# A change to a kernel

A Trainium2 kernel in raw Bass. Each change is traced through the code before it is run; then its result is given, and at the end why.

## The inputs

From the reference program:

~~~python
D_MODEL = 1024
BATCH = 1
SEQ = 256
DEPTH = 1
CTX_LEN = 256
GRID_W = 64
D_MIX = D_MODEL
RW_WIDTH = D_MIX // 2
RW_HEAD = 64
RW_HEADS = RW_WIDTH // RW_HEAD
DECAY_LORA = 64
AAA_LORA = 64
MLA_WIDTH = D_MIX - RW_WIDTH
MLA_HEADS = 8
QK_NOPE = 64
QK_ROPE = 32
QK_DIM = QK_NOPE + QK_ROPE
V_HEAD = MLA_WIDTH // MLA_HEADS
Q_LORA = 384
KV_LORA = 256
AXIS_DIM = QK_ROPE // 2
ROPE_THETA = 10000.0
Q_BLOCK = 128
NORM_EPS = 1e-6
LNX_EPS = 64e-5
ATTN_SCALE = QK_DIM ** -0.5
N_SHIFT = 3 * RW_WIDTH + 2 * DECAY_LORA + 2 * AAA_LORA
MLA_LAT = Q_LORA + KV_LORA + QK_ROPE
D_IN = N_SHIFT + RW_WIDTH + MLA_LAT + MLA_WIDTH
SPLITS = (N_SHIFT, N_SHIFT + RW_WIDTH, N_SHIFT + RW_WIDTH + MLA_LAT)
DEPTH_2 = 2
CHUNK = 64
N_META = 16
N_HEADS = 8
N_KV_HEADS = 2
HEAD_DIM = 128
KV_GROUP = N_HEADS // N_KV_HEADS
ATTN_WIDTH = N_HEADS * HEAD_DIM
IDX_HEADS = 8
IDX_DIM = 64
TOPK_MAX = 256
Q_BLOCK_2 = 64
RNN_WIDTH = D_MODEL
RNN_BLOCKS = 8
RNN_BLOCK_DIM = RNN_WIDTH // RNN_BLOCKS
def setup_inputs(seed=0):
    out = dict(first_inputs(seed))
    for name, value in second_inputs(seed + 1).items():
        if name != "x":
            out[name + "_2"] = value
    return out
def setup_inputs(seed=0):
    import zlib
    import numpy as np
    out = dict(_drawn_inputs(seed))
    spreads = {}
    factors = {'rw_w2': 7.85,
     'rw_a0': 3.393,
     'rw_kk': 3.256,
     'rw_ka': 3.158,
     'rw_lnx_g': 2.97,
     'rw_lnx_b': 4.525,
     'mla_q_norm_g': 8.0,
     'mla_kv_norm_g': 5.397,
     'mix_norm_g_2': 2.793,
     'q_norm_g_2': 8.0,
     'k_norm_g_2': 8.0,
     'rnn_ba_2': 8.0,
     'rnn_bx_2': 8.0,
     'conv_dw_b_2': 4.258,
     'conv_ln_g_2': 6.856,
     'conv_ln_b_2': 6.216,
     'ffn_norm_g_2': 4.344}
    for name, (base, spread) in spreads.items():
        noise = np.random.default_rng([zlib.crc32(name.encode()), seed]).standard_normal(out[name].shape)
        drawn = base * np.exp(spread * noise) if base else spread * noise
        out[name] = jnp.asarray(drawn.astype(out[name].dtype))
    for name, factor in factors.items():
        out[name] = (out[name] * factor).astype(out[name].dtype)
    return out
~~~

## The kernel

This version passes the check below. Parts that the changes do not touch are left out, as marked.

~~~python
from contextlib import ExitStack
import numpy as np
import concourse.bass as bass
from concourse import mybir
F32 = mybir.dt.float32
ALU = mybir.AluOpType
ACT = mybir.ActivationFunctionType
AX_X = mybir.AxisListType.X
P = 128
D = 1024
KD = D // P
TX = 256
T1 = 2 * TX
META = 16
# ... lines 15 to 17 left out
CH = 64
NCH = T1 // CH
# ... lines 20 to 74 left out
def place(spec, name):
    at = 0
# ... lines 77 to 81 left out
def over(ap, n):
    return ap.unsqueeze(1).broadcast_to((ap.shape[0], n, ap.shape[1]))
def along(ap, n):
    return ap.unsqueeze(2).broadcast_to((ap.shape[0], ap.shape[1], n))
def build(nc, x_h, const0_h, const1_h, const2_h, param1_h, param2_h, meta_h, w1_h, w2_h, out_h):
    with ExitStack() as ctx:
# ... lines 88 to 91 left out
        PS = ctx.enter_context(nc.psum_tensor("PS", [P, 8, 512], F32))
# ... lines 93 to 95 left out
        par = sb("par", [P, total(PARAM1)])
        par2 = sb("par2", [P, LAYERS, total(PARAM2)])
        H = sb("H", [P, KD, T2])
# ... lines 99 to 106 left out
        def cut(base, *shape):
            n = int(np.prod(shape))
            assert base + n <= ARENA, (base, n)
            return shaped(arena[:, base:base + n], *shape)
        def small(base, *shape):
            n = int(np.prod(shape))
            assert base + n <= 256, (base, n)
            return shaped(smalls[:, base:base + n], *shape)
        def const(buffer, spec, name, *shape):
# ... lines 116 to 125 stand in the diff
        restart = const(cst, CONST1, "restart")
        norm_g, ada_b = const(par, PARAM1, "norm_g"), const(par, PARAM1, "ada_b")
        c_in, mu = const(par, PARAM1, "c"), const(par, PARAM1, "mu", 2, 14)
        w0, a0 = const(par, PARAM1, "w0", 2, 4), const(par, PARAM1, "a0", 2, 4)
        kk_g, ka, rk = const(par, PARAM1, "kk"), const(par, PARAM1, "ka"), const(par, PARAM1, "rk")
        lnx_g, lnx_b = const(par, PARAM1, "lnx_g"), const(par, PARAM1, "lnx_b")
        mq_g, mkv_g, final_g = (const(par, PARAM1, n) for n in ("q_g", "kv_g", "final_g"))
# ... lines 133 to 143 left out
        BKF = cut(16640, 2, 4, NCH, 2, CH)
        low = cut(23808, 1024)
        FOLD = cst[:, total(CONST1) + 256:total(CONST1) + 288]
        SEL = FOLD[:, 0:2]
        SCW, ROWSG = shaped(cst[:, total(CONST1):total(CONST1) + 256], KD, 32), H[:, 4:8, META:T2]
# ... lines 149 to 156 left out
        SMS, SCAU = [cut(at, 3, 4, P) for at in (4096, 5632)], [cut(at, 2, TX) for at in (7168, 7680)]
        SCGE, STS = [cut(at, 2, TX) for at in (14080, 13568)], [cut(at, 4, TX) for at in (20736, 21760, 22784, 15616)]
        KR = USH[:, 0, :]
        TURNED = cut(37120, 512)
        LSQ, LSK = cut(28928, 3, TX), cut(29696, 2, T1)
        lent = ring[:, :, :].rearrange("p a b -> p (a b)")
# ... lines 163 to 171 stand in the diff
        AR, EX = [cut(at, 2, 4, 2, CH) for at in (14592, 37120, 10496)], cut(7936, 2, 4, CH)
        SC, MOD, G1 = small(0, KD, 2), small(16, 24, 2), small(64, KD, 2)
        C0, KA1, PC = small(80, 14), small(96, 4), small(100, 2, 4, NCH)
# ... lines 175 to 227 left out
        consts_in, consts1_in, params_in, x_in = (
            sem("consts_in"), sem("consts1_in"), sem("params_in"), sem("x_in"))
# ... lines 230 to 251 left out
        kk_sq, kk_sums, kk_var, kk_root = sem("kk_sq"), sem("kk_sums"), sem("kk_var"), sem("kk_root")
        pool_keys = sem("pool_keys")
        keys_ready, bon_in, bon_sums = sem("keys_ready"), sem("bon_in"), sem("bon_sums")
# ... lines 255 to 261 stand in the diff
        SCAN = [dict(zip(SCAN_COUNTS, zeroed[d * len(SCAN_COUNTS):])) for d in range(2)]
        SPENT = 2 * list(SCAN_COUNTS.values())
        pn_in, pn_mean, pn_sq, pn_var, pn_root, rw_ready = (
# ... lines 265 to 271 left out
        def halves(h):
            return slice(64 * h, 64 * h + 64)
        def by_chunk(ap):
            return ap.rearrange("p c (n t) -> p (c n) t", t=CH)
# ... lines 276 to 308 left out
        def keep_mla(act, j):
# ... lines 310 to 313 left out
            nc.scalar.activation(PTM[:, h % 2, :, P * t:P * t + P],
                                 PS[:, 6 + j % 2, :].rearrange("p (s q) -> p s q", s=4),
                                 ACT.Copy).then_inc(mpt_kept, 1)
        def mla_products(pe, h):
            pe.wait_ge(mpt_kept, 2 * h + 4)
            for j in range(2):
                if h:
                    pe.wait_ge(mo_kept, h - 1 + j)
                else:
                    pe.wait_ge(SCAN[j]["exps_made"], 1)
# ... lines 324 to 329 left out
        def mla_out(dve, h):
            dve.wait_ge(mo_made, h + 1)
            o = REST[halves(h % 2), 7 + h // 2, :]
            nc.vector.tensor_tensor(o, o, PS[halves(h % 2), h % 2, 0:TX], ALU.mult).then_inc(mo_kept, 1)
# ... lines 334 to 513 left out
        def sync_layers(sp):
# ... lines 515 to 526 left out
            for f in range(0, KD, 2):
                sp.wait_ge(L["h_added"], BASE[LAYERS - 1]["h_added"] + f + 2)
                sp.dma_start(out_h[:, f:f + 2, :], H[:, f:f + 2, META:T2]).then_inc(out_in, 16)
            sp.wait_ge(out_in, 16 * KD // 2)
        def tensor_layers(pe, l):
# ... lines 532 to 534 left out
            def sum_parts(src, bank, nw, done):
                mm(PS[:, bank, nw], ones, src[:, nw], start=True, stop=True).then_inc(done, 1)
# ... lines 537 to 566 left out
            def operands(j):
                src, halves_of = mix_source(j)
# ... lines 569 to 589 left out
            def plain(j, f, ks):
                w, src, nw = lslot(l, mix_slot(j), KD, 256), mix_source(j)[0], plain_tokens(l, j)
# ... lines 592 to 856 left out
        def scalar_layers(act, l):
# ... lines 858 to 861 left out
            def inverse_root(out, sums, n, done):
                a(out, sums, ACT.Ln, bias=EPSB, scale=1.0 / n)
                nc.scalar.drain()
                a(out, out, ACT.Exp, scale=-0.5).then_inc(done, 1)
            for k in range(KD if l else 0):
                act.wait_ge(L["h_added"], BASE[l - 1]["h_added"] + k + 1)
                a(GH[:, k, :], H[:, k, :], ACT.Identity, scale=q2l["mix_g"][:, k:k + 1]).then_inc(L["gained"], 1)
                a(SQ2[:, k, :], H[:, k, :], ACT.Square).then_inc(L["sq"], 1)
            a(L1, q2l["lam"], ACT.Abs)
            nc.scalar.drain()
# ... lines 872 to 883 left out
            for i in range(4):
                act.wait_ge(L["made"], B["made"] + i + 1)
                a(QIb[:, i, NQ], PS[:, i, NQ], ACT.Copy).then_inc(L["kept"], 1)
# ... lines 887 to 891 left out
            nc.scalar.drain()
# ... lines 893 to 901 left out
            def copy_a(j):
# ... lines 903 to 906 left out
                a(copies(j)[0][:, 0, 0:n], PS[:, 2 * (j % 2), 0:n], ACT.Copy).then_inc(L["copies"], 1)
            def copy_c(j):
                act.wait_ge(L["products"], B["products"] + PRODUCTS["c", j])
                n = width(j)
                a(copies(j)[0][:, 1, 0:n], PS[:, 2 * (j % 2), 0:n], ACT.Copy).then_inc(L["copies"], 1)
            def copy_g(j):
# ... lines 913 to 916 left out
                a(copies(j)[1][:, 0, 0:n], PS[:, 2 * (j % 2) + 1, n:2 * n], ACT.Copy).then_inc(L["copies"], 1)
            def copy_e(j):
                act.wait_ge(L["products"], B["products"] + PRODUCTS["e", j])
                n = width(j)
                a(copies(j)[1][:, 1, 0:n], PS[:, 2 * (j % 2), 0:n], ACT.Copy).then_inc(L["copies"], 1)
            def keep_d(j):
# ... lines 923 to 929 left out
                a(mix_to(l, j)[1], PS[:, 2 * (j % 2), 0:width(j)], ACT.Copy).then_inc(L["copies"], 1)
            def keep_plain(j, f):
# ... lines 932 to 935 left out
                a(plain_to(j, f)[:, nw], PS[:, 2 * (j % 2) + f, nw], ACT.Copy).then_inc(L["copies"], 1)
# ... lines 937 to 958 left out
            def open_gates(p):
                projected(act, l, CV_J[2 * p + 1])
                nc.scalar.drain()
                a(CVG[:, 2 * p:2 * p + 2, :], CVG[:, 2 * p:2 * p + 2, :], ACT.Sigmoid).then_inc(L["glu"], 1)
            def open_branch(to, j, done):
                projected(act, l, j - 1)
                nc.scalar.drain()
# ... lines 966 to 989 left out
            def keep_heads(r):
# ... lines 991 to 993 left out
                a(AT[:, 4 * g:4 * g + 4, first:first + rows], PS[:, 4, 0:4 * rows].rearrange("p (j q) -> p j q", j=4),
                  ACT.Copy).then_inc(L["o_kept"], 1)
# ... lines 996 to 1010 left out
            def gain(j, tiles=(0, 1)):
                for k in (2 * (j - WO_J) + f for f in tiles):
                    act.wait_ge(L["mixed"], B["mixed"] + k + 1)
                    a(GH[:, k, NQ], H[:, k, NQ], ACT.Identity, scale=q2l["ffn_g"][:, k:k + 1]).then_inc(L["gained"], 1)
                    a(SQ2[:, k, NQ], H[:, k, NQ], ACT.Square).then_inc(L["sq"], 1)
            for j in range(MIXES):
# ... lines 1017 to 1045 left out
                if j == 0:
                    nc.scalar.drain()
                    swap_halves(KSW, KIb, 32).then_inc(L["iswap2"], 1)
                if j == 1:
                    act.wait_ge(L["wi_made"], B["wi_made"] + 1)
                    a(WI.rearrange("p t h -> p (t h)"), PS[:, 4, 0:16], ACT.Copy).then_inc(L["wi_kept"], 1)
                if 2 <= j < 6:
                    rectify(j - 2)
                if j == 5:
                    projected(act, l, Q_J + 3)
                    nc.scalar.drain()
# ... lines 1057 to 1059 left out
                if j == 6:
                    projected(act, l, K_J)
                    nc.scalar.drain()
# ... lines 1063 to 1067 left out
                if j == 11:
                    nc.scalar.drain()
# ... lines 1070 to 1072 left out
                if j == V_J + 2:
                    for t, (_, rows) in enumerate(KT):
                        act.wait_ge(L["v_turned"], B["v_turned"] + t + 1)
                        a(Vb[0:rows, t, :], PS[0:rows, 4 + t, 0:256], ACT.Copy).then_inc(L["v_kept"], 1)
# ... lines 1077 to 1080 left out
                if j == 16:
                    act.wait_ge(L["coef"], B["coef"] + 1)
                    nc.scalar.drain()
# ... lines 1084 to 1094 left out
                if j == 19:
                    nc.scalar.drain()
# ... lines 1097 to 1146 left out
            for j in range(QUADS):
                act.wait_ge(L["quad_part"], B["quad_part"] + 3 * j + 1)
                a(CA[:, j % 2, 0:nh], regions(j, nh)[0], ACT.Copy).then_inc(L["quad_copied"], 1)
# ... lines 1150 to 1152 left out
            for fp in range(4):
                act.wait_ge(L["fold_made"], B["fold_made"] + 3 * fp + 1)
                a(CA[:, fp % 2, 0:nh], regions(fp, nh)[0], ACT.Copy).then_inc(L["fold_copied"], 1)
        def add_tiles(v, out, tiles, half):
            v.tensor_tensor(half, tiles[:, 0:4], tiles[:, 4:8], ALU.add)
            v.drain()
            v.tensor_tensor(half[:, 0:2], half[:, 0:2], half[:, 2:4], ALU.add)
            v.drain()
            return v.tensor_tensor(out, half[:, 0], half[:, 1], ALU.add)
        def weight_sums(e, w, to):
# ... lines 1163 to 1166 left out
            e.drain()
            e.tensor_tensor(to[:, 1], to[:, 0], a11, ALU.subtract)
            e.drain()
            return e.tensor_tensor(to[:, 3], a12, to[:, 1], ALU.subtract)
        def token_sums(e, even, odd, to, n0, n1):
# ... lines 1172 to 1175 left out
            e.drain()
            e.tensor_tensor(to[:, 1], odd[..., n1], to[:, 0], ALU.subtract)
            e.drain()
            return e.tensor_tensor(to[:, 3], odd[..., n0], to[:, 1], ALU.subtract)
        def vector_layers(dve, l):
            v = nc.vector
            tt, ts, stt = v.tensor_tensor, v.tensor_scalar, v.scalar_tensor_tensor
            dr = v.drain
# ... lines 1184 to 1214 left out
            if l == 0:
                dve.wait_ge(fn_sq, KD)
                add_tiles(v, SQF[:, META:T2], SQ1[:, :, 0:TX], SQ1[:, 0:4, 0:TX]).then_inc(fn_added, 1)
# ... lines 1218 to 1221 left out
            dve.drain().then_inc(L["lam_one"], 1)
# ... lines 1223 to 1241 left out
            if l == 0:
# ... lines 1243 to 1247 left out
                tt(MIX[:, META:T2], MIX[:, META:T2], RSF[:, META:T2], ALU.mult).then_inc(mix_in, 1)
# ... lines 1249 to 1394 left out
            for j in range(1, WO_J):
# ... lines 1396 to 1406 left out
                if j == CONV_SUM_J[l] + 3:
                    dve.wait_ge(L["conv_root"], B["conv_root"] + 1)
                    tt(CVG[:, :, NQ], CVG[:, :, NQ], over(TQ[:, 0, NQ], 8), ALU.mult).then_inc(L["conv_normed"], 1)
# ... lines 1410 to 1569 left out
        def pool_layers(pool, l):
# ... lines 1571 to 1581 left out
            def mix_sums(i):
# ... lines 1583 to 1589 left out
                g.drain()
                g.tensor_tensor(to[:, 1], to[:, 0], w11, ALU.subtract).then_inc(L["summed"], 1)
                g.drain()
                g.tensor_tensor(to[:, 2], w12, to[:, 1], ALU.subtract).then_inc(L["summed"], 1)
                g.tensor_tensor(w21, w11, w21, ALU.subtract).then_inc(L["summed"], 1)
            def back_halves(x, to, a, b, done):
                n = a.stop - a.start
                g.drain()
                g.tensor_tensor(to[:, 1, :, 0:n], x[:, :, 1, b], to[:, 0, :, 0:n], ALU.subtract)
                g.drain()
# ... lines 1600 to 1612 left out
            for p in range(FT // 2):
# ... lines 1614 to 1619 left out
                g.drain()
# ... lines 1621 to 1624 left out
        def heads(c):
            return slice(CH * c, CH * c + CH)
# ... lines 1627 to 1635 left out
        def chunk_sums(pe, n, banks):
            for q in range(4):
                for d in range(2):
                    c = chunk_at(d, n)
                    t = halves(c % 2)
                    last = nc.tensor.matmul(PS[:, banks[d], P * q:P * q + P], DT[t, d, c // 2, P * q:P * q + P], mask[t, d, :],
                                            start=True, stop=True)
                    if q == 3:
                        last.then_inc(SCAN[d]["sums_made"], 1)
        def chunk_exps(act, n, d, bank):
            S = SCAN[d]
            act.wait_ge(S["sums_made"], n + 1)
            sums = PS[:, bank, :].rearrange("p (c s t) -> p c s t", c=4, s=2)
            nc.scalar.activation(PC[:, d, :, chunk_at(d, n)], sums[:, :, 1, CH - 1 if d == 0 else 0], ACT.Exp, scale=-DECAY)
            nc.scalar.activation(AR[n % 3][:, d].rearrange("p c s t -> p (c s t)"), PS[:, bank, :], ACT.Exp, scale=-DECAY)
            nc.scalar.activation(EX[:, d], sums[:, :, 1, :], ACT.Exp, scale=DECAY).then_inc(S["exps_made"], 1)
        def prepare(dve, n, d):
            v, S, c = nc.vector, SCAN[d], chunk_at(d, n)
            dve.wait_ge(S["exps_made"], n + 1)
            ar = AR[n % 3][:, d]
            v.scalar_tensor_tensor(ar[:, :, 0, :], ar[:, :, 0, :], -1.0,
# ... lines 1657 to 1662 stand in the diff
            mm = nc.tensor.matmul
            each = [(q, h) for q in range(4) for h in range(2)]
            def first_products(n, d):
                S, c = SCAN[d], chunk_at(d, n)
                pe.wait_ge(S["prepared"], n + 1)
                pe.wait_ge(S["bk_ready"], n + 1)
                if n == 1:
                    pe.wait_ge(S["exps_made"], 2)
# ... lines 1671 to 1678 stand in the diff
                if (q, h) == (0, 0):
                    pe.wait_ge(S["prepared"], n + 1)
                    pe.wait_ge(S["bk_ready"], n + 1)
                    if n >= 2:
                        pe.wait_ge(S["s_kept"], n - 1)
                c, o = chunk_at(d, n), halves(h)
                last = mm(PS[halves(1 - h), 4 * d + 3, w * q:w * q + w], BKF[o, d, q, c, 1 - h, :],
                          AR[n % 3][o, d, q, :, :].rearrange("p s t -> p (s t)")[:, 0:w], start=True, stop=True)
                if (q, h) == (3, 1):
                    last.then_inc(S["b_made"], 1)
            def turn(n, d):
                S, c = SCAN[d], chunk_at(d, n)
                if n < NCH - 1:
                    pe.wait_ge(S["a_kept"], n + 2)
                    pe.wait_ge(S["first_masked"], n + 2)
                else:
                    pe.wait_ge(S["u_kept"], n)
                for q in range(4):
                    last = nc.tensor.transpose(PS[:, 4 * d + 2, P * q:P * q + P],
                                               BKF[:, d, q, c, :, :].rearrange("p s t -> p (s t)"), ident)
# ... lines 1699 to 1705 stand in the diff
                    pe.wait_ge(S["first_ready"], n + 1)
# ... lines 1707 to 1727 stand in the diff
                    pe.wait_ge(S["b_kept"], min(m + 2, NCH))
                    if m:
                        pe.wait_ge(S["s_kept"], m)
                last = mm(PS[halves(h), 4 * d + 3, heads(q)], MKA[o, m % 2, d, q, :], VU[o, chunk_at(d, m), q, h, :],
# ... lines 1732 to 1734 left out
            def state_part(m, d, q, h):
                S = SCAN[d]
                if (q, h) == (0, 0):
                    pe.wait_ge(S["v_made"], m + 1)
                last = mm(PS[halves(h), 4 * d + 3, heads(q)], AR[m % 3][halves(h), d, q, 0, :],
                          ST[halves(h), m % 2, d, q, :], start=False, stop=q == 3)
                if (q, h) == (3, 1):
                    last.then_inc(S["rh_made"], 1)
            def output_product(n, d, q, h):
                S, c = SCAN[d], chunk_at(d, n)
# ... lines 1745 to 1747 left out
                last = mm(PS[halves(h), 4 * d + 1, heads(4 + q)], BKF[halves(h), d, q, c, h, :],
                          AR[n % 3][halves(h), d, q, 1, :], start=True, stop=True)
                if (q, h) == (3, 1):
                    last.then_inc(S["r_made"], 1)
            def right_sides(n):
                m = n - 1
                for d in range(2):
                    for q, h in each:
                        if m >= 1:
                            state_part(m, d, q, h)
                for d in range(2):
                    for q, h in each:
                        if 4 <= n < NCH:
                            output_product(n, d, q, h)
            def solve(m, d):
                S, par = SCAN[d], m % 2
                pe.wait_ge(S["t_kept"], m + 1)
                pe.wait_ge(S["exps_made"], min(m + 3, NCH))
# ... lines 1766 to 1772 stand in the diff
            def state_step(m, d):
                S = SCAN[d]
                pe.wait_ge(S["u_kept"], m + 1)
                for q, h in each:
                    last = mm(PS[halves(h), 4 * d + 3, heads(4 + q)], BKN[:, m % 2, d, q, heads(h)],
                              VU[:, chunk_at(d, m), q, h, :], start=True, stop=True)
                last.then_inc(S["s_made"], 1)
            def output_value(m, d, q, h):
                S, o = SCAN[d], halves(1 - h)
                if (q, h) == (0, 0):
                    pe.wait_ge(S["r_kept"], min(m - 2, NCH // 2))
                last = mm(PS[halves(h), 4 * d + 1, heads(4 + q)], VU[o, chunk_at(d, m), q, h, :], MRK[o, m % 2, d, q, :],
# ... lines 1785 to 1787 left out
            def output(m, d, q, h):
                S, par, o = SCAN[d], m % 2, halves(h)
# ... lines 1790 to 1792 left out
                out = PS[o, 4 * d + 1, heads(4 + q)]
                mm(out, ST[o, par, d, q, :], AR[m % 3][o, d, q, 1, :], start=False, stop=False)
                last = mm(out, VU[o, chunk_at(d, m), q, h, :], MRB[o, par, d, q, :], start=False, stop=q == 3)
                if (q, h) == (3, 1):
                    last.then_inc(S["y_made"], 1)
# ... lines 1798 to 1806 stand in the diff
                            key_product(n + 1, d, q, h)
                        if l == 5 and m >= 4:
                            output_value(m, d, q, h)
            for d in range(2):
                first_products(0, d)
            for d in range(2):
                for q, h in each:
                    key_product(0, d, q, h)
            for n in range(NCH + 1):
                m = n - 1
                for l in range(1, 6):
# ... lines 1818 to 1820 left out
                    if l == 1 and n < NCH - 1:
                        if n:
                            for d in range(2):
                                pe.wait_ge(SCAN[d]["t_kept"], n)
# ... lines 1825 to 1843 left out
                    if l == 5 and m >= 4:
                        for d in range(2):
                            for q, h in each:
                                output(m, d, q, h)
        def scalar_scan(act):
            a = nc.scalar.activation
            def q4(bank):
                return bank.rearrange("p (q x) -> p q x", q=4)
# ... lines 1852 to 1864 stand in the diff
                a(RH[:, d], q4(PS[:, 4 * d + 3, 0:256]), ACT.Copy).then_inc(S["rh_kept"], 1)
            def keep_solved(m, d):
                S = SCAN[d]
                act.wait_ge(S["u_made"], m + 1)
# ... lines 1869 to 1874 stand in the diff
                if n >= 2:
                    act.wait_ge(S["s_made"], n - 1)
                a(BKN[:, n % 2, d], q4(PS[:, 4 * d + 2, :]), ACT.Copy).then_inc(S["t_kept"], 1)
            for d in range(2):
                keep_first(0, d)
            for n in range(NCH + 1):
                m = n - 1
                for l in range(1, 6):
# ... lines 1883 to 1887 left out
                            chunk_exps(act, n + 1, d, 4 * d + 2)
                    if l == 2 and m >= 0:
# ... lines 1890 to 1895 stand in the diff
                    if l == 2 and m >= 0:
                        keep_solved(m, 1)
# ... lines 1898 to 1901 left out
                    if l == 5 and m >= 4:
                        for d in range(2):
                            S, c = SCAN[d], chunk_at(d, m)
                            act.wait_ge(S["y_made"], m - 3)
                            a(YF[:, d, :, heads(c - 4)], q4(PS[:, 4 * d + 1, 256:512]), ACT.Copy).then_inc(S["y_kept"], 1)
        def pool_scan(pool):
            tt = nc.gpsimd.tensor_tensor
            def scale_keys(n, d):
                S, c = SCAN[d], chunk_at(d, n)
                pool.wait_ge(S["exps_made"], n + 1)
                bk = BKF[:, d, :, c, :, :]
                tt(bk, bk, EX[:, d].unsqueeze(2).broadcast_to((P, 4, 2, CH)), ALU.mult).then_inc(S["bk_ready"], 1)
            for d in range(2):
# ... lines 1915 to 1928 stand in the diff
                            pool.wait_ge(S["s_kept"], m)
                            tt(SP[:, d], ST[:, m % 2, d], along(PC[:, d, :, c], CH), ALU.mult).then_inc(S["sp_ready"], 1)
# ... lines 1931 to 1933 left out
        def vector_scan(dve):
            v = nc.vector
            tt, dr = v.tensor_tensor, v.drain
            def q4(bank):
                return bank.rearrange("p (q x) -> p q x", q=4)
            def part(bank, n, s):
                return q4(bank[:, 0:512 if n >= 4 else 256])[:, :, CH * s:CH * s + CH]
            def turned(n, l, d):
                S = SCAN[d]
                dve.wait_ge(S["z_ready"], 4 * n + l)
                z, w = (ZW[:, n % 2, d, i].rearrange("p q t -> p (q t)") for i in range(2))
                v.transpose(w, z).then_inc(S["w_ready"], 1)
            def first_mask(n, d):
                S = SCAN[d]
# ... lines 1948 to 1959 stand in the diff
                z, w = (ZW[:, n % 2, d, i].rearrange("p q t -> p (q t)") for i in range(2))
                v.transpose(z, w).then_inc(S["first_ready"], 1)
            def key_products(n, d):
                S = SCAN[d]
                dve.wait_ge(S["b_made"], n + 1)
                if n >= 2:
                    dve.wait_ge(S["v_made"], n - 1)
                last = tt(MKA[:, n % 2, d], part(PS[:, 4 * d + 3, :], n, 0), over(mask[:, d, 0:CH], 4), ALU.mult)
                if n >= 4:
                    if n >= 6:
                        dve.wait_ge(S["yv_made"], n - 5)
                    last = tt(MRK[:, n % 2, d], part(PS[:, 4 * d + 3, :], n, 1), over(mask[:, d, CH:P], 4), ALU.mult)
                last.then_inc(S["b_kept"], 1)
# ... lines 1973 to 1981 stand in the diff
                tt(MRB[:, n % 2, d], q4(PS[:, 4 * d + 1, 256:512]), over(mask[:, d, CH:P], 4), ALU.mult
                   ).then_inc(S["r_kept"], 1)
            def state(m, d):
                S, c = SCAN[d], chunk_at(d, m)
# ... lines 1986 to 1988 left out
                for q in range(4):
                    made, end, to = PS[:, 4 * d + 3, heads(4 + q)], PC[:, d, q, c:c + 1], ST[:, (m + 1) % 2, d, q, :]
# ... lines 1991 to 2030 left out
        def _(sp):
            sp.dma_start(par[:, 0:total(PARAM1)], param1_h).then_inc(params_in, 16)
            sp.dma_start(c0[:, :], const0_h).then_inc(consts_in, 16)
            sp.dma_start(XT, x_h).then_inc(x_in, 16)
            for n in range(R1):
# ... lines 2036 to 2042 left out
                if n == WIN + 1:
                    sp.dma_start(cst[:, 0:total(CONST1)], const1_h).then_inc(consts1_in, 16)
                    sp.dma_start(H[:, :, 0:META], meta_h).then_inc(consts2_in, 16)
# ... lines 2046 to 2051 left out
        def _(pe):
            mm = nc.tensor.matmul
            pe.wait_ge(consts_in, 16)
# ... lines 2055 to 2060 left out
            def gate_products(part):
                for c in (0, 1):
                    for d in range(2):
                        at = 512 + P * (2 * part + c)
# ... lines 2065 to 2183 left out
            for n in range(PLAIN_N, UQ):
                slot_wait(pe, n)
                for f in range(2):
# ... lines 2187 to 2195 left out
                    if i == 25:
                        pe.wait_ge(tile_kept, plain_made(23))
                        pe.wait_ge(kk_var, 1)
                        mm(PS[64:96, 6, :], FOLD, KR, start=True, stop=True).then_inc(tile_made, 1)
# ... lines 2200 to 2331 left out
        def _(act):
            a = nc.scalar.activation
            def inverse_root(out, sums, n, e, done):
                a(out, sums, ACT.Ln, bias=EPSN[:, e:e + 1], scale=1.0 / n)
                nc.scalar.drain()
# ... lines 2337 to 2349 left out
            for n in range(ADA, WIN):
# ... lines 2351 to 2354 left out
                a(ROWS[:, 256 * n:256 * n + 256], PS[:, n % 4, 0:256], ACT.Copy).then_inc(tile_kept, 1)
# ... lines 2356 to 2373 left out
            def copy_part(s, name, to):
                act.wait_ge(shift_products, shift_part(s, name))
                bank = PS[:, 2 * (s % 2) + 1, TX:T1] if name == "g" else PS[:, 2 * (s % 2), 0:TX]
                a(to, bank, ACT.Copy).then_inc(shift_copies, 1)
            for s, n in enumerate(SHIFTS):
                if n - 1 in GATE_N:
                    g = GATE_N.index(n - 1)
                    act.wait_ge(tile_made, WIN + g + 1)
                    a(ROWSG[:, g, :], PS[:, 4, 0:256], ACT.Copy).then_inc(tile_kept, 1)
# ... lines 2383 to 2403 left out
                if s == 5:
                    nc.scalar.drain()
                    a(KSS, KSS, ACT.Exp, scale=-0.5).then_inc(kk_root, 1)
            for i, (rows, width, dst, func) in WIN_TILES.items():
# ... lines 2408 to 2413 left out
                if i == 23:
                    act.wait_ge(keys_ready, 2)
                    nc.scalar.drain()
                    a(LSQ, REST[:, 4:7, :], ACT.Square)
                    a(LSK, KVL[:, 0:2, :], ACT.Square).then_inc(lat_sq, 1)
                if i == 24:
                    act.wait_ge(tile_made, KR_MADE)
                    a(KVL[64:96, 2, :], PS[64:96, 6, :], ACT.Copy).then_inc(tile_kept, 1)
# ... lines 2422 to 2435 left out
            keep_queries(1, halves(0), halves(1), 2).then_inc(mq_kept, 1)
# ... lines 2437 to 2441 left out
            for h in range(8):
                act.wait_ge(mk_made, h + 1)
                a(KM[0:64, h, :], PS[halves(h % 2), h % 4, :], ACT.Copy).then_inc(mk_kept, 1)
# ... lines 2445 to 2448 left out
            for t in range(4):
                act.wait_ge(mv_made, t + 1)
                a(VM[:, t, :], PS[:, t, :], ACT.Copy).then_inc(mv_kept, 1)
# ... lines 2452 to 2470 left out
            act.drain().then_inc(steps_over, 1)
# ... lines 2472 to 2475 left out
            for k in range(KD):
                act.wait_ge(x1_kept, k + 1)
                a(GH[:, k, META:T2], XT[:, k, TX:T1], ACT.Identity, scale=FM[:, k:k + 1]).then_inc(L["gained"], 1)
                a(SQ1[:, k, 0:TX], XT[:, k, TX:T1], ACT.Square).then_inc(fn_sq, 1)
                a(SQ2[:, k, META:T2], XT[:, k, TX:T1], ACT.Square, scale=final_g[:, k:k + 1]).then_inc(L["sq"], 1)
# ... lines 2481 to 2483 left out
        def _(pool):
            g = nc.gpsimd
            def shift_sums(s):
# ... lines 2487 to 2493 left out
                g.drain()
                g.tensor_tensor(to[:, 1], to[:, 0], w11, ALU.subtract).then_inc(shift_summed, 1)
                g.drain()
                g.tensor_tensor(to[:, 2], w12, to[:, 1], ALU.subtract).then_inc(shift_summed, 1)
                g.tensor_tensor(w21, w11, w21, ALU.subtract).then_inc(shift_summed, 1)
            for s in range(len(SHIFTS)):
                if s == 1:
                    pool.wait_ge(h_ready, TOKENS + 3)
                shift_sums(s)
# ... lines 2503 to 2512 stand in the diff
            for d in range(2):
                if d:
                    pool.wait_ge(shift_products, 49)
                for h in range(2):
                    o = halves(h)
                    g.tensor_tensor(slots_of(BKF[o, d], h).rearrange("p (b n) t -> p b n t", n=4),
                                    KK[o].rearrange("p b (n t) -> p b n t", t=CH),
                                    two(GATES[d])[o].rearrange("p b (n t) -> p b n t", t=CH), ALU.mult)
                g.drain().then_inc(pool_keys, 1)
            pool.wait_ge(keys_ready, 2)
            pool.wait_ge(shifted, shifted_of(9))
            for h in range(2):
                o = halves(h)
                g.tensor_tensor(KDS[o].rearrange("p c (n t) -> p c n t", t=CH), BKF[o, 0, :, 4:8, 1 - h, :],
                                BKF[o, 1, :, 4:8, 1 - h, :], ALU.add)
            g.drain()
            g.tensor_tensor(KDS, KDS, SH[:, 0:4, TX:T1], ALU.mult)
            g.drain()
            g.tensor_tensor(KDS, KDS, along(rk, TX), ALU.mult)
            g.drain().then_inc(bon_in, 1)
            pool_scan(pool)
            pool.drain().then_inc(steps_over, 1)
# ... lines 2535 to 2537 left out
        def _(dve):
            v = nc.vector
            tt, ts, stt = v.tensor_tensor, v.tensor_scalar, v.scalar_tensor_tensor
            dr = v.drain
# ... lines 2542 to 2550 left out
            dve.wait_ge(consts_in, 16)
# ... lines 2552 to 2641 left out
            for d in range(2):
                dve.wait_ge(gates_scaled, d + 1)
                for h in range(2):
                    o = halves(h)
                    last = tt(slots_of(BKF[o, d], 1 - h), by_chunk(GATES[d][o]), by_chunk(SH[o, 4:8, :]), ALU.mult)
                last.then_inc(keys_ready, 1)
            r = slice(64, 96)
# ... lines 2649 to 2661 left out
            v.tensor_copy(KM[r, :, :], over(KVL[r, 2, :], 8))
            dve.wait_ge(swap_made, 2)
            tt(TURNED.rearrange("p (h t) -> p h t", h=2), PS[:, 4, :].rearrange("p (h t) -> p h t", h=2), over(msin, 2),
               ALU.mult).then_inc(lat_normed, 1)
            tt(QM[r, :, :], QM[r, :, :], over(mcos[r], 8), ALU.mult)
# ... lines 2667 to 2672 stand in the diff
                    if i == 2:
                        dve.wait_ge(gate_rows, 1)
                        tt(MOD[:, 16:24, :], PS[:, 7, 0:16].rearrange("p (m c) -> p m c", c=2), along(ada_b[:, 16:24], 2),
# ... lines 2676 to 2694 left out
            dve.drain().then_inc(steps_over, 1)
# ... lines 2696 to 2721 left out
            tt(GH[:, :, 0:META], H[:, :, 0:META], along(q2[0]["mix_g"], META), ALU.mult).then_inc(fm_ready, 1)
# ... lines 2723 to 2765 left out
def columns(a):
    a = np.asarray(a)
    return a.reshape(-1, P).T
# ... lines 2769 to 2774 left out
def layout_first(v):
    par = {"norm_g": columns(v["norm_g"]), "ada_b": columns(v["ada_b"]),
# ... lines 2777 to 2790 left out
def layout_layer(v, l):
    g = lambda n: v[n + "_2"][l]
    par = {"mix_g": columns(g("mix_norm_g")), "q_g": columns(g("q_norm_g")), "k_g": columns(g("k_norm_g")),
# ... lines 2794 to 2800 left out
    at = np.cumsum([0, 1024, 256, 256, 512, 64, 8, 1024, 1024, 2048, 3072])
# ... lines 2802 to 2835 left out
~~~

## The check

Each version is built for the chip and then run in the instruction-level simulator with its race detector on. The run must end, and the outputs must be finite and agree with the reference within bounds. A version can fail by a data race, a semaphore race, a deadlock, NaN or inf, wrong values, a read of memory that it has not written, or a refusal by the build. The simulator fills memory that was never written with NaN and refuses most reads of bytes that still belong to an earlier tile.

## Change 1, to the kernel above

~~~diff
--- before.py
+++ after.py
@@ -116,10 +116,7 @@
             at, n = place(spec, name)
             return shaped(buffer[:, at:at + n], *(shape or (n,)))
         ident, ones = const(c0, CONST0, "ident"), const(c0, CONST0, "ones")
-        def level_mask(d, l):
-            i = 6 * d + l
-            return H[:, i // 4, META + CH * (i % 4):META + CH * (i % 4) + CH]
-        eye = H[:, 3, META:META + CH]
+        LEVEL_MASKS = [H[:, d, META:META + 5 * 32].rearrange("p (l t) -> p l t", t=32) for d in range(2)]
         blk, perm32 = const(cst, CONST1, "blk"), const(cst, CONST1, "perm32")
         mcos, msin = const(cst, CONST1, "mcos"), const(cst, CONST1, "msin")
         mask, lev = const(cst, CONST1, "mask", 2, 128), const(cst, CONST1, "lev", 6, CH)
@@ -163,9 +160,9 @@
         def lend(i, *shape):
             return shaped(lent[:, 512 * i:512 * i + int(np.prod(shape))], *shape)
         VU = lend(0, NCH, 4, 2, CH)
-        XL = [lend(at, 2, 4, CH) for at in range(8, 12)] + [cut(38144, 2, 4, CH)]
-        ZW = lend(12, 2, 2, 2, 4, CH)
-        AS, RH, P1 = cut(11520, 2, 4, CH), cut(12032, 2, 4, CH), cut(38656, 2, 2 * CH)
+        XL = [lend(at, 2, 4, 32) for at in range(8, 12)]
+        ZW, ZF = lend(12, 2, 2, 2, 4, 32), lend(14, 2, 2, 4, CH)
+        AS, RH, P1 = [cut(at, 2, 4, CH) for at in (11520, 38144)], cut(12032, 2, 4, CH), cut(38656, 2, 2 * CH)
         BKN = cut(24832, 2, 2, 4, 128)
         MKA, MRB, MRK = cut(26880, 2, 2, 4, CH), cut(27904, 2, 2, 4, CH), cut(28928, 2, 2, 4, CH)
         ST, SP = cut(29952, 2, 2, 4, CH), cut(7424, 2, 4, CH)
@@ -255,7 +252,7 @@
         steps_over, vt_made, vt_kept = sem("steps_over"), sem("vt_made"), sem("vt_kept")
         zeroed = [sem(f"zeroed{i}") for i in range(70)]
         SCAN_COUNTS = dict(
-            a_made=NCH, a_kept=NCH, first_masked=NCH, first_ready=NCH, b_made=NCH, b_kept=NCH, t_made=NCH, t_kept=NCH, xl_ready=5 * NCH, z_ready=4 * NCH,
+            a_made=NCH, a_kept=NCH, first_masked=NCH, first_ready=NCH, b_made=NCH, b_kept=NCH, t_made=NCH, t_kept=NCH, xl_ready=4 * NCH, z_ready=4 * NCH,
             p_made=5 * NCH, p_kept=5 * NCH, dz_made=5 * NCH, first_summed=NCH, w_ready=4 * NCH, bk_ready=NCH, v_made=NCH, rh_made=NCH - 1, rh_kept=NCH, yv_made=NCH // 2,
             u_made=NCH, u_kept=NCH, s_made=NCH - 1, s_kept=NCH - 1, sp_ready=NCH - 2, y_made=NCH // 2,
             y_kept=NCH // 2, r_made=NCH // 2, r_kept=NCH // 2, zf_ready=NCH, sums_made=NCH, exps_made=NCH, prepared=NCH)
@@ -1657,6 +1654,12 @@
                                    KK[:, c // 4:8:2, CH * (c % 4):CH * (c % 4) + CH], ALU.mult, ALU.mult)
             v.tensor_tensor(ar[:, :, 1, :], ar[:, :, 1, :], SH[:, 0:4, heads(c)], ALU.mult).then_inc(S["prepared"], 1)
         GROWN = (1, 0)
+        def quad_of(h, b):
+            return slice(64 * h + 32 * b, 64 * h + 32 * b + 32)
+        def near(d):
+            return slice(32, 64) if d == 0 else slice(0, 32)
+        def far(d):
+            return slice(0, 32) if d == 0 else slice(32, 64)
         def columns(w, l, s):
             return w.rearrange("p (a s b) -> p a s b", s=2, b=1 << l)[:, :, s, :]
         def tensor_scan(pe):
@@ -1671,8 +1674,12 @@
                 elif n:
                     pe.wait_ge(S["u_kept"], n - 1)
                 for q, h in each:
-                    a, b, o = AR[n % 3][halves(h), d, q, 0, :], BKF[halves(h), d, q, c, h, :], halves(h)
-                    last = mm(PS[o, 4 * d + 2, heads(q)], a, b, start=True, stop=True)
+                    a, b = AR[n % 3][halves(h), d, q, 0, :], BKF[halves(h), d, q, c, h, :]
+                    for i in range(2):
+                        both = i != d
+                        to = heads(q) if both else slice(CH * q + near(d).start, CH * q + near(d).stop)
+                        last = mm(PS[quad_of(h, i), 4 * d + 2, to], a[:, 32 * i:32 * i + 32],
+                                  b if both else b[:, 32 * i:32 * i + 32], start=True, stop=True)
                 last.then_inc(S["a_made"], 1)
             def key_product(n, d, q, h):
                 w, S = P if n >= 4 else CH, SCAN[d]
@@ -1699,7 +1706,8 @@
                 last.then_inc(S["t_made"], 1)
             def level(n, l, d):
                 S = SCAN[d]
-                pe.wait_ge(S["xl_ready"], 5 * n + l)
+                if l < 5:
+                    pe.wait_ge(S["xl_ready"], 4 * n + l)
                 if l > 1:
                     pe.wait_ge(S["z_ready"], 4 * n + l - 1)
                 else:
@@ -1707,21 +1715,33 @@
                     if n:
                         pe.wait_ge(S["zf_ready"], n)
                 for q, h in each:
-                    last = mm(PS[halves(h), 4 * d, 32 * q:32 * q + 32], XL[l - 1][halves(h), d, q, :],
-                              columns(ZW[halves(h), n % 2, d, 0, q, :], l, GROWN[d]), start=True, stop=True)
+                    if l < 5:
+                        for i in range(2):
+                            o = quad_of(h, i)
+                            last = mm(PS[o, 4 * d, 16 * q:16 * q + 16], XL[l - 1][o, d, q, :],
+                                      columns(ZW[o, n % 2, d, 0, q, :], l, GROWN[d]), start=True, stop=True)
+                    else:
+                        o = quad_of(h, 1 - d)
+                        last = mm(PS[quad_of(h, d), 4 * d, 32 * q:32 * q + 32], AS[n % 2][o, d, q, far(d)],
+                                  ZW[o, n % 2, d, 0, q, :], start=True, stop=True)
                 last.then_inc(S["p_made"], 1)
-            def grow(n, l, d, q, h):
+            def grow(n, l, d):
                 S = SCAN[d]
-                if (q, h) == (0, 0):
-                    pe.wait_ge(S["p_kept"], 5 * n + l)
-                    if l > 1:
-                        pe.wait_ge(S["w_ready"], 4 * n + l - 1)
-                    else:
-                        pe.wait_ge(S["first_summed"], n + 1)
-                last = mm(PS[halves(h), 4 * d, 256 + 32 * q:288 + 32 * q], ZW[halves(h), n % 2, d, 1, q, :],
-                          P1[halves(h), d, 32 * q:32 * q + 32], start=True, stop=True)
-                if (q, h) == (3, 1):
-                    last.then_inc(S["dz_made"], 1)
+                pe.wait_ge(S["p_kept"], 5 * n + l)
+                if l > 1:
+                    pe.wait_ge(S["w_ready"], 4 * n + l - 1)
+                else:
+                    pe.wait_ge(S["first_summed"], n + 1)
+                n_out = 16 if l < 5 else 32
+                for q, h in each:
+                    for i in range(2):
+                        o, at = quad_of(h, i), slice(n_out * q, n_out * q + n_out)
+                        if l < 5 or i == d:
+                            w, src = ZW[o, n % 2, d, 1, q, :], P1[o, d, at]
+                        else:
+                            w, src = FOLD[o, :], ZW[o, n % 2, d, 0, q, :]
+                        last = mm(PS[o, 4 * d, 256 + at.start:256 + at.stop], w, src, start=True, stop=True)
+                last.then_inc(S["dz_made"], 1)
             def value(m, d, q, h):
                 o, S = halves(1 - h), SCAN[d]
                 if (q, h) == (0, 0):
@@ -1766,7 +1786,7 @@
                 pe.wait_ge(S["zf_ready"], m + 1)
                 pe.wait_ge(S["rh_kept"], m + 1)
                 for q, h in each:
-                    last = mm(PS[halves(h), 4 * d + 2, heads(q)], ZW[halves(h), par, d, 0, q, :], RH[halves(h), d, q, :],
+                    last = mm(PS[halves(h), 4 * d + 2, heads(q)], ZF[halves(h), par, d, q, :], RH[halves(h), d, q, :],
                               start=True, stop=True)
                     if (q, h) == (3, 1):
                         last.then_inc(S["u_made"], 1)
@@ -1798,9 +1818,10 @@
             def growths(n, l):
                 m = n - 1
                 for d in range(2):
+                    if n < NCH:
+                        grow(n, l, d)
+                for d in range(2):
                     for q, h in each:
-                        if n < NCH:
-                            grow(n, l, d, q, h)
                         if l == 1 and m >= 0:
                             value(m, d, q, h)
                         if l == 4 and n < NCH - 1:
@@ -1852,13 +1873,12 @@
             def keep_first(n, d):
                 S = SCAN[d]
                 act.wait_ge(S["a_made"], n + 1)
-                if n:
-                    act.wait_ge(S["xl_ready"], 5 * n)
-                a(AS[:, d], q4(PS[:, 4 * d + 2, 0:256]), ACT.Copy).then_inc(S["a_kept"], 1)
+                a(AS[n % 2][:, d], q4(PS[:, 4 * d + 2, 0:256]), ACT.Copy).then_inc(S["a_kept"], 1)
             def keep_product(n, l, d):
                 S = SCAN[d]
                 act.wait_ge(S["p_made"], 5 * n + l)
-                a(P1[:, d], PS[:, 4 * d, 0:128], ACT.Copy).then_inc(S["p_kept"], 1)
+                w = 64 if l < 5 else 128
+                a(P1[:, d, 0:w], PS[:, 4 * d, 0:w], ACT.Copy).then_inc(S["p_kept"], 1)
             def keep_right_side(m, d):
                 S = SCAN[d]
                 act.wait_ge(S["rh_made"] if m else S["v_made"], m if m else 1)
@@ -1869,6 +1889,12 @@
                 for h in range(2):
                     last = a(VU[halves(h), chunk_at(d, m), :, h, :], q4(PS[halves(h), 4 * d + 2, 0:256]), ACT.Copy)
                 last.then_inc(S["u_kept"], 1)
+            def keep_corner(n, d):
+                S = SCAN[d]
+                act.wait_ge(S["z_ready"], 4 * n + 4)
+                for h in range(2):
+                    o = quad_of(h, d)
+                    a(ZF[o, n % 2, d, :, far(d)], ZW[o, n % 2, d, 0], ACT.Copy)
             def keep_turned(n, d):
                 S = SCAN[d]
                 act.wait_ge(S["t_made"], n + 1)
@@ -1890,6 +1916,8 @@
                         keep_right_side(m, 1)
                         keep_solved(m, 0)
                     if l == 5 and n < NCH:
+                        for d in range(2):
+                            keep_corner(n, d)
                         keep_turned(n, 0)
                     if l == 1 and m >= 0:
                         keep_right_side(m, 0)
@@ -1915,14 +1943,15 @@
                 scale_keys(0, d)
             for n in range(NCH):
                 m = n - 1
-                for l in range(1, 6):
+                for l in range(1, 5):
                     for d in range(2):
                         S = SCAN[d]
                         if l == 1:
                             pool.wait_ge(S["a_kept"], n + 1)
                         if n:
                             pool.wait_ge(S["p_made"], 5 * (n - 1) + l)
-                        tt(XL[l - 1][:, d], AS[:, d], over(level_mask(d, l), 4), ALU.mult).then_inc(S["xl_ready"], 1)
+                        tt(XL[l - 1][:, d], AS[n % 2][:, d, :, near(d)], over(LEVEL_MASKS[d][:, l, :], 4), ALU.mult
+                           ).then_inc(S["xl_ready"], 1)
                     if l == 2 and 1 <= m < NCH - 1:
                         for d in range(2):
                             S, c = SCAN[d], chunk_at(d, m)
@@ -1948,12 +1977,12 @@
                 dve.wait_ge(S["a_kept"], n + 1)
                 if n >= 2:
                     dve.wait_ge(S["u_made"], n - 1)
-                tt(ZW[:, n % 2, d, 1], q4(PS[:, 4 * d + 2, 0:256]), over(level_mask(d, 0), 4), ALU.mult
+                tt(ZW[:, n % 2, d, 1], q4(PS[:, 4 * d + 2, 0:256])[:, :, near(d)], over(LEVEL_MASKS[d][:, 0, :], 4), ALU.mult
                    ).then_inc(S["first_masked"], 1)
             def first_inverse(n, d):
                 S, w = SCAN[d], ZW[:, n % 2, d, 1]
                 dve.wait_ge(S["first_masked"], n + 1)
-                tt(w, w, over(eye, 4), ALU.add).then_inc(S["first_summed"], 1)
+                tt(w, w, over(FOLD, 4), ALU.add).then_inc(S["first_summed"], 1)
             def first_turned(n, d):
                 S = SCAN[d]
                 dve.wait_ge(S["first_summed"], n + 1)
@@ -1973,9 +2002,13 @@
             def grown(n, l, d):
                 S = SCAN[d]
                 dve.wait_ge(S["dz_made"], 5 * n + l)
-                z = columns(ZW[:, n % 2, d, 0].rearrange("p q t -> p (q t)"), l, GROWN[d])
-                dz = PS[:, 4 * d, 256:384].rearrange("p (a b) -> p a b", b=1 << l)
-                tt(z, z, dz, ALU.add).then_inc(S["z_ready"] if l < 5 else S["zf_ready"], 1)
+                if l < 5:
+                    z = columns(ZW[:, n % 2, d, 0].rearrange("p q t -> p (q t)"), l, GROWN[d])
+                    dz = PS[:, 4 * d, 256:320].rearrange("p (a b) -> p a b", b=1 << l)
+                    tt(z, z, dz, ALU.add).then_inc(S["z_ready"], 1)
+                else:
+                    v.tensor_copy(ZF[:, n % 2, d, :, near(d)], PS[:, 4 * d, 256:384].rearrange("p (q t) -> p q t", q=4)
+                                  ).then_inc(S["zf_ready"], 1)
             def output_part(n, d):
                 S = SCAN[d]
                 dve.wait_ge(S["r_made"], n - 3)
@@ -2503,10 +2536,11 @@
                 if s == 1:
                     pool.wait_ge(consts1_in, 16)
                     for d in range(2):
-                        for l in range(6):
-                            g.tensor_tensor(level_mask(d, l), lev[:, l, :], mask[:, 1 - d, 0:CH], ALU.mult)
-                    pool.wait_ge(consts_in, 16)
-                    g.tensor_tensor(eye, ident[:, 0:CH], ident[:, CH:P], ALU.add)
+                        for i in range(4):
+                            o, at = slice(32 * i, 32 * i + 32), slice(32 * (i % 2), 32 * (i % 2) + 32)
+                            g.drain()
+                            g.tensor_tensor(LEVEL_MASKS[d][o], lev[o, 0:5, at], over(mask[o, 1 - d, at], 5), ALU.mult)
+                    g.drain()
             g.drain()
             pool.wait_ge(dir_ready, 1)
             pool.wait_ge(lora_kept, 4)
@@ -2667,6 +2701,7 @@
             dr()
             dve.wait_ge(lat_root, 2)
             tt(QM[r, :, :], QM[r, :, :], PM[r, :, :].rearrange("p i (h t) -> p (i h) t", h=2), ALU.add).then_inc(roped, 1)
+            v.memset(ZF, 0.0)
             for i in range(17):
                 if i < 16:
                     dve.wait_ge(ms_made, i + 1)
~~~

### Trace

1. Hunks in order.
   - Masks: `level_mask`/`eye` become `LEVEL_MASKS`, in H rows 0 and 1, columns 16 to 176.
   - Buffers: XL is 4×256 elements, ZW halves, and ZF is new at lent 7168–8192. AS becomes two buffers (11520, 38144).
   - Count: `xl_ready` goes from 5·NCH to 4·NCH.
   - Helpers: `quad_of`, `near`, `far`.
   - `first_products`: 32-row output blocks in bank 4d+2.
   - `level`/`grow`: 32×32 tiles in bank 4d; level 5 uses AS far and FOLD.
   - `solve`: reads ZF.
   - `growths`: both grows come first.
   - `keep_first`: loses its `xl_ready` wait. `keep_product`: width 64 or 128.
   - `keep_corner`: new on ScalarE, no increment.
   - `pool_scan`: levels 1–4.
   - `first_mask`, `first_inverse`, `grown`: narrowed.
   - Pool mask build: rewritten. VectorE: `v.memset(ZF, 0.0)`.

2. Masks. Old rows were `i // 4` for i up to 11 plus eye in row 3, columns 16–272. The new ones are a subset, so no new bytes of H are taken. Each of four quads is written as [32,5,32] from `lev[o, 0:5, at]` and `mask[o, 1 - d, at]`, starting at partitions 0, 32, 64, 96, all SBUF, legal on GpSimd. Both sources come after `pool.wait_ge(consts1_in, 16)`. The dropped `consts_in` wait served only `ident`, no longer read there. Output and inputs share partitions, and a `g.drain()` stands before each of these writes and after the last. Closed.

3. Space. ZW: 2·2·2·4·32 = 1024, lent 6144–7168. ZF: 2·2·4·64 = 1024, 7168–8192. Together these are exactly the old ZW. AS[1]: 38144 + 512 = 38656, where P1 starts. No overlap.

4. `first_products`. For d=0, i=0 the near columns 32:64 get b[:, 0:32]; for i=1 all 64 columns are written, so near holds the diagonal block and far the off-diagonal block. For d=1, i=0 writes all and i=1 puts b[:, 32:64] at 0:32. Row tile is half h and output quads lie in the same half, so h=0 and h=1 never share a bank × quadrant. Does `keep_first` read unwritten PSUM at quad (h,d), far columns? `chunk_sums` fills 512 columns, and `chunk_exps` names bank `4 * d + 2`, so old data can stand there; no start flag erases data, only bits. Those AS values are never used: level 5 reads `AS[n % 2][o, d, q, far(d)]` with o = quad_of(h, 1 - d), which was written. The chunk-0 bank choice is left out; earlier phases also use banks 2 and 6 (`PS[:, n % 4, ...]`, `6 + j % 2`).

5. Levels 1–4. `columns` on 32 columns gives a·b = 16 for every l (8×2 at l=1, 1×16 at l=4). Output is 16q..16q+16; P1 width 64; dz 256:320. `grown` views 128 columns as [64/b, b] and dz as [64/b, b]: they match. All quads are written. FOLD as `eye`: the use `mm(PS[64:96, 6, :], FOLD, KR, ...)` reads it as a [128,32] sum over partitions modulo 32, which fits four stacked identities. Its writer is left out; a PE read before the scan precedes the new reads, and DVE's own order to that writer cannot be seen.

6. Level 5, d=0. P1 on quad 0 = AS[quad 1, 0:32]ᵀ · z11, then grow gives W00ᵀ · P1, the corner of the transposed inverse. For the other quad FOLD copies z11. `grown` puts both in ZF near (32:64). `keep_corner` puts z00 in ZF quad 0, columns 0:32. Quad 1, columns 0:32 stays zero from the memset. For d=1: quad 1 near = corner, quad 1 far = z11, quad 0 near = z00, quad 0 far zero. The result is the full block inverse. The dropped level-5 mask covered a block lying wholly on one side of the diagonal, so it would change nothing if `lev` is 0/1 (its contents are left out). Stale P1 columns 64:128 in quads 1−d are copied at l=5 but unread.

7. Row tiles in bank 4d: level 5 writes quad (h,d) from row quad (h,1−d), after grow 4 wrote it from row quad (h,d). Are two row tiles in flight there? Level 5 waits `z_ready` 4n+4, which follows `dz_made` 5n+4. Grow 5 waits `p_kept` 5n+5. Ordered.

8. `keep_corner` carries no increment. Does `solve(m)` see it? Solve waits `t_kept` m+1, and for d=0 `keep_turned(n, 0)` is issued right after both corners on ScalarE, a strict FIFO queue by the Trainium skill's TensorE page. For d=1 the `keep_turned` call is in left-out lines below; the visible text puts that group after. WAR on ZF: n=2 rewrites ZF[0] after `z_ready` 12, which follows PE work of iteration 2; solve(0), in iteration 1, is earlier in PE order. ZW reuse: `first_mask(n)` waits `u_made` n−1, so solve(n−2), which itself waited for the corner's `t_kept`. Closed.

9. `keep_first` without `xl_ready`. For n=2, AS[0] was last read by Pool at chunk 0 and by level(0,5). PE reaches first_products(2) in iteration 1, after level(0,4) waited `xl_ready` 4 and after level(0,5); the Trainium skill says matmuls complete in program order, so `a_made` 3 covers both. At n=7 the same holds. `xl_ready` peaks at 4·8 = 32 = 4·NCH.

10. `growths` order. grow(n,l,1) now precedes value(m,0). Could ScalarE sit in `keep_right_side(m, 0)` before `keep_product(n, 1, 1)`? For m ≥ 1 that waits `rh_made`, made by state parts that also need values, issued after both grows in the old order if `right_sides` follows `growths`; then the old order would have blocked too. The five left-out lines before `chunk_exps` fit both products being kept first. For l=4 the key product moves behind grow 1, which needs only `p_kept` and `w_ready`. No cycle visible.

11. The memset. It writes lent 7168–8192 of `ring`, the weight ring, right after `roped`. The old first write there was `first_mask(0)`, behind `a_kept`, so behind all earlier PE reads. The memset is behind only `swap_made` 2 and `lat_root` 2. ScalarE keeps KM and VM from `mk_made` and `mv_made` after `keep_queries`; if the products behind `mv_made` still read a weight slot at those bytes, the write races. Slot numbers, ring size and the increments of `lat_root` are in left-out lines. This stays open, not shown.
    Its later order is fine: `z_ready` from the same VectorE follows it before ScalarE writes ZF, with drains between.

12. Weighing. The algebra, sizes, counts and reuse distances close. Matmul tiles (64 rows by 32 columns, or 32 by 32 at 96) start on allowed multiples of 32. Riskiest new access: the early memset into the ring, whose only printed guards are `dve.wait_ge(swap_made, 2)` and `dve.wait_ge(lat_root, 2)`. A race there is possible, not established. `keep_corner` is closed by `pe.wait_ge(S["t_kept"], m + 1)`. The forecast is a pass, with a data race at the memset as the main alternative.

Verdict before the run: it passes the check (chance of passing: 66 in 100).

### Result

The version passed the check. It also gave the right result on a Trainium2 chip.

## Why change 1 passed

A near version failed with a data race:

~~~text
PsumBankConflict: PSUM bank conflict (core 0): PE WRITE(PS) and the earlier PE WRITE(PS) both use PSUM bank 2, partitions 32-63, and nothing orders them: the earlier instruction is PE instruction #1209 and engine PE is only synchronized with PE instructions through #1175. PSUM collision: two Tensor Engine matmuls from different row tiles (stationary operands at SBUF partitions 32 and 0, tiling mode 32x32) write the same PSUM bank quadrant (partitions 32-63 and 32-63) without ordering. The PE array runs different row tiles of one tiling mode concurrently; on trn2 this is NRT error 1004 (PSUM_COLLISION) at 4 or more fp32 columns per matmul and silently wrong sums at 1-2 columns.
[cut]
~~~

From that version to this one (the hunks that bear on the fault; 3 others are left out):

~~~diff
--- before.py
+++ after.py
@@ -162,5 +162,5 @@
         VU = lend(0, NCH, 4, 2, CH)
         XL = [lend(at, 2, 4, 32) for at in range(8, 12)]
-        ZW, ZO = lend(12, 2, 2, 2, 4, 32), lend(14, 2, 2, 4, 32)
+        ZW, ZF = lend(12, 2, 2, 2, 4, 32), lend(14, 2, 2, 4, CH)
         AS, RH, P1 = [cut(at, 2, 4, CH) for at in (11520, 38144)], cut(12032, 2, 4, CH), cut(38656, 2, 2 * CH)
         BKN = cut(24832, 2, 2, 4, 128)
@@ -1784,10 +1787,6 @@
                 pe.wait_ge(S["rh_kept"], m + 1)
                 for q, h in each:
-                    o, other = quad_of(h, d), quad_of(h, 1 - d)
-                    mm(PS[other, 4 * d + 2, heads(q)], ZW[other, par, d, 0, q, :], RH[other, d, q, :],
-                       start=True, stop=False)
-                    mm(PS[o, 4 * d + 2, heads(q)], ZW[o, par, d, 0, q, :], RH[o, d, q, :], start=True, stop=True)
-                    last = mm(PS[other, 4 * d + 2, heads(q)], ZO[o, par, d, q, :], RH[o, d, q, :],
-                              start=False, stop=True)
+                    last = mm(PS[halves(h), 4 * d + 2, heads(q)], ZF[halves(h), par, d, q, :], RH[halves(h), d, q, :],
+                              start=True, stop=True)
                     if (q, h) == (3, 1):
                         last.then_inc(S["u_made"], 1)
@@ -1890,4 +1890,10 @@
                     last = a(VU[halves(h), chunk_at(d, m), :, h, :], q4(PS[halves(h), 4 * d + 2, 0:256]), ACT.Copy)
                 last.then_inc(S["u_kept"], 1)
+            def keep_corner(n, d):
+                S = SCAN[d]
+                act.wait_ge(S["z_ready"], 4 * n + 4)
+                for h in range(2):
+                    o = quad_of(h, d)
+                    a(ZF[o, n % 2, d, :, far(d)], ZW[o, n % 2, d, 0], ACT.Copy)
             def keep_turned(n, d):
                 S = SCAN[d]
@@ -1911,4 +1917,6 @@
                         keep_solved(m, 0)
                     if l == 5 and n < NCH:
+                        for d in range(2):
+                            keep_corner(n, d)
                         keep_turned(n, 0)
                     if l == 1 and m >= 0:
@@ -2000,5 +2008,5 @@
                     tt(z, z, dz, ALU.add).then_inc(S["z_ready"], 1)
                 else:
-                    v.tensor_copy(ZO[:, n % 2, d].rearrange("p q t -> p (q t)"), PS[:, 4 * d, 256:384]
+                    v.tensor_copy(ZF[:, n % 2, d, :, near(d)], PS[:, 4 * d, 256:384].rearrange("p (q t) -> p q t", q=4)
                                   ).then_inc(S["zf_ready"], 1)
             def output_part(n, d):
~~~

The change splits each 64×64 chunk inverse into 32×32 blocks, so the easiest break is two TensorE matmuls from different row tiles meeting in one PSUM bank and quadrant with nothing between them. The Trainium skill's PSUM page gives the rule and the message repeats it: row tiles of one tiling mode run concurrently, and software must order them.

The near version broke it. Its `solve` wrote `PS[other, 4 * d + 2, heads(q)]` first from `ZW[other, par, d, 0, q, :]` and then, with `start=False`, from `ZO[o, par, d, q, :]`: output quadrant `other`, row tiles `other` and `o`, no wait between. For d=0, h=0 that is bank 2, partitions 32-63, stationary operands at 32 and then 0, which are the message's bank, partitions and pair of operand starts; the message does not say which operand came first. It prints no source line, but in the printed scan code no other matmul into bank 2 has a stationary operand of 32 rows, as the message's tiling mode 32x32 requires.

Here `ZF` holds the whole inverse, assembled by `grown` and `keep_corner`, and `solve` issues one matmul per half, `ZF[halves(h), par, d, q, :]` with `start=True, stop=True`. Each half's output quadrants then come from that half's row tile only. The remaining cross-quad product, level 5 in bank `4 * d`, is held behind grow 4 by the wait for `z_ready` at `4 * n + l - 1`, and grow 5 is held behind level 5 by `pe.wait_ge(S["p_kept"], 5 * n + l)`.

The trace in hindsight. Steps 4 and 7 tested the deciding rule for `first_products` and level 5. For `solve` the trace checked visibility and reuse in step 8 but never named its row tiles; the single half-wide `ZF` matmul closes that.

Step 7 is incomplete: it follows quad (h,d) from grow 4 through level 5 to grow 5, but not the return to level 1 of the next chunk. There the level-1 wait `zf_ready` at n, after `dz_made`, gives the order.

Step 11 has two false details, and neither changes its conclusion. The old first write to lent 7168–8192 was `first_mask(1)`, not `first_mask(0)`, because those bytes were the `n % 2 == 1` half of the old `ZW`. The memset is also not behind only `swap_made` and `lat_root`: it follows VectorE's earlier waits too, such as `dve.wait_ge(gates_scaled, d + 1)`. Steps 5, 8, 10 and 11 rested on left-out lines: the writer of `FOLD`, the d=1 `keep_turned`, the loop order, and the ring's readers before `v.memset(ZF, 0.0)`. The passing run settles the memset doubt of step 11 for the race detector.

To carry over. When a TensorE product is split into blocks that sum into one output, check for each PSUM bank and 32-partition quadrant that consecutive matmuls of one tiling mode either share a row tile or are separated by a wait that covers the earlier one or an explicit drain.
